# A change to a kernel

A Trainium2 kernel in Tile. Each change is traced through the code before it is run; then its result is given, and at the end why.

## The inputs

From the reference program:

~~~python
D_MODEL = 1024
BATCH = 1
SEQ = 1024
DEPTH = 2
N_EVEN = (DEPTH + 1) // 2
N_ODD = DEPTH // 2
CHUNK = 128
EPS = 1e-6
F32 = jnp.float32
RET_HEADS = 4
RET_DK = 256
RET_DV = 256
RET_QK = RET_HEADS * RET_DK
RET_V = RET_HEADS * RET_DV
ROPE_BASE = 10000.0
SSD_INNER = D_MODEL
SSD_HEADDIM = 64
SSD_HEADS = SSD_INNER // SSD_HEADDIM
SSD_GROUPS = 2
SSD_HPG = SSD_HEADS // SSD_GROUPS
SSD_STATE = 128
SSD_CONV = 4
SSD_CONV_CH = SSD_INNER + 2 * SSD_GROUPS * SSD_STATE
IN_SIZES = (RET_QK, RET_QK, RET_V, RET_V, SSD_INNER, SSD_CONV_CH, SSD_HEADS)
IN_PROJ = sum(IN_SIZES)
MIX_WIDTH = RET_V + SSD_INNER
S5_GROUP = 16
S5_GROUPS = D_MODEL // S5_GROUP
S5_STATE = 64
D_FF = 4 * D_MODEL
kernel_name = "hybrid_retention_ssd_s5_trunk"
~~~

The reference program's inputs, by name, type and shape:

~~~text
x: float32 [1, 1024, 1024]
pre_mix_norm: float32 [2, 1024]
post_mix_norm: float32 [2, 1024]
pre_mlp_norm: float32 [2, 1024]
post_mlp_norm: float32 [2, 1024]
w_in: float32 [1, 1024, 6672]
conv_w: float32 [1, 4, 1536]
conv_b: float32 [1, 1536]
dt_bias: float32 [1, 16]
a_log: float32 [1, 16]
d_ssd: float32 [1, 16]
ssd_norm: float32 [1, 1024]
w_out: float32 [1, 2048, 1024]
lam_re: float32 [1, 64, 64]
lam_im: float32 [1, 64, 64]
log_step: float32 [1, 64]
b_re: float32 [1, 64, 64, 16]
b_im: float32 [1, 64, 64, 16]
c_re: float32 [1, 64, 16, 64]
c_im: float32 [1, 64, 16, 64]
d_s5: float32 [1, 1024]
w_glu_a: float32 [1, 1024, 1024]
w_glu_b: float32 [1, 1024, 1024]
w_up: float32 [2, 1024, 4096]
w_down: float32 [2, 4096, 1024]
~~~

## The kernel

This version passes the check below.

~~~python
from contextlib import ExitStack
import numpy as np
import concourse.bass as bass
import concourse.tile as tile
from concourse import mybir
F32 = mybir.dt.float32
F32R = mybir.dt.float32r
AF = mybir.ActivationFunctionType
ALU = mybir.AluOpType
D = 1024
L = 1024
NB = 512
EPS = 1e-6
MAGIC = 12582912.0
class Trunk:
    def __init__(self, tc, es, a, out, upto=99):
        self.tc, self.nc, self.a, self.out, self.upto = tc, tc.nc, a, out, upto
        self.n = 0
        self.ph = ""
        pool = lambda name, bufs, **k: es.enter_context(tc.tile_pool(name=name, bufs=bufs, **k))
        self.sb = pool("sb", 1)
        self.cp = pool("cp", 1)
        self.ps = pool("ps", 6, space=bass.MemoryType.PSUM)
        self.dr = pool("dr", 1, space=bass.MemoryType.DRAM)
        self.bufs = dict(
            raw=2, whi=3, wlo=3, hT=1, hTl=1, acc=4, xt=2, p2=16, q2=10, nat=8, xc=6, xr=2, tmp=2, lm=2,
            xx=2, ret=2, kz=2, sml=12, dtt=10, wB=1, rope=2, junk=1,
        )
        self.sides = []
        self.psbufs = dict(mm=6, side=2)
    def T(self, tag, shape, dt=F32):
        self.n += 1
        return self.sb.tile(shape, dt, tag=tag, name=f"{tag}_{self.n}", bufs=self.bufs[tag])
    def P(self, tag="mm", shape=(128, 512)):
        self.n += 1
        return self.ps.tile(list(shape), F32, tag=tag, name=f"{tag}{self.ph}_{self.n}", bufs=self.psbufs[tag])
    def C(self, shape, dt=F32):
        self.n += 1
        return self.cp.tile(shape, dt, tag=f"c{self.n}", name=f"c{self.n}")
    def load_const(self, name, shape):
        t = self.C(shape)
        self.nc.sync.dma_start(t, self.a[name])
        return t
    def bc(self, ap, shape):
        return ap.to_broadcast(shape)
    def push(self, gen, steps, span):
        s = [gen, span / steps, 0.0]
        self.sides.append(s)
        return s
    def step(self, s):
        try:
            next(s[0])
        except StopIteration:
            self.sides.remove(s)
    def tick(self, us):
        for s in list(self.sides):
            s[2] += us
            while s in self.sides and s[2] >= s[1]:
                s[2] -= s[1]
                self.step(s)
    def finish(self, *sides):
        for s in sides:
            while s in self.sides:
                self.step(s)
    def split(self, hi, lo, src):
        nc = self.nc
        nc.scalar.copy(hi, src)
        nc.vector.tensor_tensor(lo, src, hi.bitcast(F32), op=ALU.subtract)
    def chunk(self, src):
        raw = self.T("raw", [128, 1024])
        self.nc.sync.dma_start(raw, src)
        r = []
        for i in range(2):
            hi, lo = self.T("whi", [128, 512], F32R), self.T("wlo", [128, 512], F32R)
            self.split(hi, lo, raw[:, i * 512 : i * 512 + 512])
            r.append((hi, lo))
        return r
    def mm3(self, out, lhs, rhs, first, last):
        mm = self.nc.tensor.matmul
        mm(out, lhs[0], rhs[0], start=first, stop=False)
        mm(out, lhs[0], rhs[1], start=False, stop=False)
        mm(out, lhs[1], rhs[0], start=False, stop=last)
    def col(self, src, acts):
        P = self.P()
        w = self.chunk(src)
        for k in range(8):
            s = slice((k % 4) * 128, (k % 4) * 128 + 128)
            hi, lo = w[k // 4]
            self.mm3(P, (hi[:, s], lo[:, s]), acts[k], k == 0, k == 7)
        self.tick(5.2)
        return P
    def row(self, srcs, acts):
        Ps = [self.P() for _ in range(4)]
        nk = 2 * len(srcs)
        for kc, src in enumerate(srcs):
            w = self.chunk(src)
            for kk in range(2):
                k = 2 * kc + kk
                for t in range(4):
                    s = slice(t * 128, t * 128 + 128)
                    self.mm3(Ps[t], (acts[k][0][:, s], acts[k][1][:, s]), w[kk], k == 0, k == nk - 1)
            self.tick(5.2)
        return Ps
    def pow_(self, out, x, e):
        self.nc.gpsimd.tensor_tensor(out, x, e, op=ALU.pow)
    def rstd(self, ss, scale, eps, post=1.0, w=1):
        g = self.nc.gpsimd
        v, r = self.T("sml", [128, w]), self.T("sml", [128, w])
        if isinstance(eps, float):
            g.tensor_scalar(v, ss, scale, eps, op0=ALU.mult, op1=ALU.add)
        else:
            g.tensor_tensor(v, ss, eps, op=ALU.add)
        self.pow_(r, v, self.neghalf[:, :w])
        if post != 1.0:
            g.tensor_scalar(r, r, post, None, op0=ALU.mult)
        return r
    def sumsq(self, src):
        junk = self.T("junk", list(src.shape), mybir.dt.bfloat16)
        ss = self.T("sml", [128, 1])
        self.nc.scalar.activation(junk, src, AF.Square, accum_out=ss)
        return ss
    def wB(self, name, i):
        t = self.T("wB", [128, 1024])
        self.nc.sync.dma_start(t, self.a[name][i : i + 1, :].partition_broadcast(128))
        return t
    def hT_new(self):
        hi, lo = self.T("hT", [128, 8, 512], F32R), self.T("hTl", [128, 8, 512], F32R)
        return hi, lo
    def prenorm_T(self, src, norm, i, hT):
        nc = self.nc
        w = self.wB(norm, i)
        hi, lo = self.hT_new()
        hT += [(hi[:, k], lo[:, k]) for k in range(8)]
        for t in range(4):
            x = self.T("xt", [128, 1024])
            nc.sync.dma_start(x, src(t))
            r = self.rstd(self.sumsq(x), 1.0 / D, EPS)
            nc.vector.scalar_tensor_tensor(x, x, r, w, op0=ALU.mult, op1=ALU.mult)
            for q in range(2):
                P = self.P("side")
                for k in range(4):
                    c = (4 * q + k) * 128
                    nc.tensor.transpose(P[:, k * 128 : k * 128 + 128], x[:, c : c + 128], self.ident)
                s = (slice(None), slice(4 * q, 4 * q + 4), slice(t * 128, t * 128 + 128))
                self.split(hi[s], lo[s], P.rearrange("p (k n) -> p k n", k=4))
            yield
    def postnorm(self, acc, res, norm, i, dst, fold=1.0):
        nc, g = self.nc, self.nc.gpsimd
        w = self.wB(norm, i)
        for t in range(4):
            h = self.T("xt", [128, 1024])
            nc.sync.dma_start(h, res(t))
            ss = [self.sumsq(y) for y in acc[t]]
            if len(ss) > 1:
                g.tensor_tensor(ss[0], ss[0], ss[1], op=ALU.add)
            r = self.rstd(ss[0], fold * fold / D, EPS, post=fold)
            n = D // len(acc[t])
            for q, y in enumerate(acc[t]):
                s = slice(q * n, q * n + n)
                nc.vector.scalar_tensor_tensor(y, y, r, w[:, s], op0=ALU.mult, op1=ALU.mult)
                nc.vector.tensor_tensor(h[:, s], h[:, s], y, op=ALU.add)
            nc.sync.dma_start(dst(t), h)
            yield
    def accumulate(self, acc, c, Ps, first):
        nc = self.nc
        for t in range(4):
            d = acc[t][:, c * 512 : c * 512 + 512]
            if first:
                nc.scalar.copy(d, Ps[t])
            else:
                nc.vector.tensor_tensor(d, Ps[t], d, op=ALU.add)
    def mlp(self, i, hT, before_last, hT_free):
        nc, a = self.nc, self.a
        acc = None
        for q in range(4):
            if q == 3:
                before_last()
            hid = []
            for f in range(8):
                P = self.col(a["w_up"][i, q * 8 + f], hT)
                r = self.T("tmp", [128, 512])
                nc.scalar.activation(r, P, AF.Relu)
                nc.vector.tensor_tensor(r, r, r, op=ALU.mult)
                hi, lo = self.T("p2", [128, 512], F32R), self.T("p2", [128, 512], F32R)
                self.split(hi, lo, r)
                hid.append((hi, lo))
            if q == 3:
                hT_free()
            if acc is None:
                acc = [self.T("acc", [128, 1024]) for _ in range(4)]
            for c in range(2):
                Ps = self.row([a["w_down"][i, c, q * 4 + kc] for kc in range(4)], hid)
                self.accumulate(acc, c, Ps, q == 0)
        return [[x] for x in acc]
    def mix0_setup(self):
        nc = self.nc
        self.R = [self.C([128, 512]) for _ in range(4)]
        self.S = [self.C([128, 512]) for _ in range(2)]
        self.halo = self.C([128, 12, 3])
        self.convw = self.load_const("convw", [128, 12, 5])
        self.zeta = self.load_const("zeta", [128, 4])
        self.decs = self.load_const("decs", [128, 4])
        self.epsx = self.load_const("epsx", [128, 4])
        self.ssdw = self.load_const("ssdw", [128, 8])
        hp = self.C([128, 3, 16])
        nc.sync.dma_start(hp, self.a["headp"].partition_broadcast(128))
        self.dtb = hp[:, 0]
        self.A = self.C([128, 16])
        self.pow_(self.A, self.ebase[:, :16], hp[:, 1])
        nc.vector.tensor_scalar(self.A, self.A, -1.0, None, op0=ALU.mult)
        self.Dh = self.C([128, 16])
        nc.vector.tensor_scalar(self.Dh, hp[:, 2], 0.5, None, op0=ALU.mult)
        self.cst = [self.dr.tile([16, 512], F32, tag=f"cst{b}", name=f"cst{b}") for b in range(2)]
    def dt_chain(self, b, hT, dd):
        nc, v = self.nc, self.nc.vector
        raw = self.T("raw", [128, 8, 16])
        nc.sync.dma_start(raw, self.a["w_dt"])
        hi, lo = self.T("whi", [128, 8, 16], F32R), self.T("wlo", [128, 8, 16], F32R)
        self.split(hi, lo, raw)
        P = self.P("side", (128, 64))
        for t in range(4):
            s = slice(t * 128, t * 128 + 128)
            for k in range(8):
                self.mm3(P[:, t * 16 : t * 16 + 16], (hT[k][0][:, s], hT[k][1][:, s]), (hi[:, k], lo[:, k]), k == 0, k == 7)
        N = lambda: self.T("dtt", [128, 4, 16])
        x, e, s, s2, p = N(), N(), N(), N(), N()
        v.tensor_tensor(x, P.rearrange("p (c h) -> p c h", c=4), self.dtb.unsqueeze(1).to_broadcast([128, 4, 16]), op=ALU.add)
        v.scalar_tensor_tensor(s, x, -1.0, x, op0=ALU.mult, op1=ALU.min)
        self.pow_(e, self.ebase.rearrange("p (c h) -> p c h", c=4), s)
        v.tensor_scalar(s, e, 2.0, None, op0=ALU.add)
        v.reciprocal(s, s)
        v.tensor_tensor(s, s, e, op=ALU.mult)
        v.tensor_tensor(s2, s, s, op=ALU.mult)
        v.tensor_scalar(p, s2, 1.0 / 19, None, op0=ALU.mult)
        for d in range(17, 1, -2):
            v.scalar_tensor_tensor(p, p, 1.0 / d, s2, op0=ALU.add, op1=ALU.mult)
        v.scalar_tensor_tensor(p, p, 1.0, s, op0=ALU.add, op1=ALU.mult)
        v.tensor_scalar(p, p, 2.0, None, op0=ALU.mult)
        dt = N()
        v.scalar_tensor_tensor(dt, x, 0.0, p, op0=ALU.max, op1=ALU.add)
        dA = N()
        v.tensor_tensor(dA, dt, self.A.unsqueeze(1).to_broadcast([128, 4, 16]), op=ALU.mult)
        dt2 = N()
        v.tensor_scalar(dt2, dt, 0.5, None, op0=ALU.mult)
        fl = lambda t: t.rearrange("p c h -> p (c h)")
        P = self.P("side", (128, 128))
        nc.tensor.matmul(P[:, 0:64], self.tri, fl(dA), start=True, stop=True)
        nc.tensor.matmul(P[:, 64:128], self.ones, fl(dA), start=True, stop=True)
        cs, dec, ecs, cdec = N(), N(), N(), N()
        v.tensor_copy(fl(cs), P[:, 0:64])
        v.tensor_tensor(fl(dec), P[:, 64:128], fl(cs), op=ALU.subtract)
        nc.scalar.activation(dec, dec, AF.Exp)
        nc.scalar.activation(ecs, cs, AF.Exp)
        nc.scalar.activation(fl(cdec), P[:, 64:128], AF.Exp)
        v.tensor_scalar(ecs, ecs, 0.5, None, op0=ALU.mult)
        P = self.P("side", (128, 512))
        for c in range(4):
            nc.tensor.matmul(P[:16, c * 128 : c * 128 + 128], dA[:, c], self.tri, start=True, stop=True)
        t = self.T("lm", [128, 512])
        nc.scalar.copy(t[:16], P[:16])
        nc.sync.dma_start(self.cst[b], t[:16])
        dd.update(dt2=dt2, cs=cs, dec=dec, ecs=ecs, cdec=cdec)
        yield
    def rotary(self, P1, P2, cos, sin):
        v = self.nc.vector
        o = [self.T("p2", [128, 512]) for _ in range(2)]
        for i, (Pa, Pb, op) in enumerate(((P1, P2, ALU.subtract), (P2, P1, ALU.add))):
            t = self.T("tmp", [128, 512])
            v.tensor_tensor(o[i], Pa, cos, op=ALU.mult)
            v.tensor_tensor(t, Pb, sin, op=ALU.mult)
            v.tensor_tensor(o[i], o[i], t, op=op)
        return o
    def ret_dense(self, b, p, hT, cos, sin):
        a = self.a
        V = []
        for P in self.row([a["win_row"][p, kc] for kc in range(4)], hT):
            t = self.T("p2", [128, 512])
            self.nc.scalar.copy(t, P)
            V.append(t)
        qk = []
        for h in range(2 * p, 2 * p + 2):
            q = self.rotary(self.col(a["win_col"][2 * h], hT), self.col(a["win_col"][2 * h + 1], hT), cos, sin)
            k = self.rotary(self.col(a["win_col"][8 + 2 * h], hT), self.col(a["win_col"][9 + 2 * h], hT), cos, sin)
            qk.append((q, k))
        return V, qk
    def ret_side(self, b, p, V, qk, out):
        nc, v, mm = self.nc, self.nc.vector, self.nc.tensor.matmul
        out += [self.T("nat", [128, 512]) for _ in range(4)]
        for hh in range(2):
            h = 2 * p + hh
            g = float((1.0 - 2.0 ** (-5.0 - h)) ** 128)
            q, k = qk[hh]
            for c in range(4):
                s = slice(c * 128, c * 128 + 128)
                first = b == 0 and c == 0
                vc = V[c][:, hh * 256 : hh * 256 + 256]
                P = self.P("side")
                for i in range(2):
                    mm(P[:, 0:128], k[i][:, s], q[i][:, s], start=i == 0, stop=i == 1)
                for i in range(2):
                    nc.tensor.transpose(P[:, 128 + i * 128 : 256 + i * 128], k[i][:, s], self.ident)
                sm = self.T("ret", [128, 128])
                v.scalar_tensor_tensor(sm, P[:, 0:128], self.decs[:, h : h + 1], self.tri, op0=ALU.mult, op1=ALU.mult)
                kz = self.T("kz", [128, 256])
                nc.scalar.activation(kz, P[:, 128:384], AF.Identity, scale=self.zeta[:, h : h + 1])
                Y = self.P("side", (128, 256))
                mm(Y, sm, vc, start=True, stop=first)
                if not first:
                    for i in range(2):
                        mm(Y, q[i][:, s], self.R[h][:, i * 256 : i * 256 + 256], start=False, stop=i == 1)
                if not (b == 1 and c == 3):
                    U = self.P("side")
                    for i in range(2):
                        mm(U[:, i * 256 : i * 256 + 256], kz[:, i * 128 : i * 128 + 128], vc, start=True, stop=True)
                    if first:
                        v.tensor_copy(self.R[h], U)
                    else:
                        v.scalar_tensor_tensor(self.R[h], self.R[h], g, U, op0=ALU.mult, op1=ALU.add)
                st, mv = self.T("sml", [128, 6]), self.T("sml", [128, 2])
                v.bn_stats(st, Y)
                v.bn_aggr(mv, st)
                r = self.rstd(mv[:, 1:2], 1.0, self.epsx[:, h : h + 1], post=0.5)
                v.tensor_scalar(out[c][:, hh * 256 : hh * 256 + 256], Y, mv[:, 0:1], r, op0=ALU.subtract, op1=ALU.mult)
                yield
    def gate(self, srcs, hT, ys):
        nc = self.nc
        for t, P in enumerate(self.row(srcs, hT)):
            th = self.T("tmp", [128, 512])
            nc.scalar.activation(th, P, AF.Tanh, scale=0.5)
            nc.vector.scalar_tensor_tensor(th, th, 1.0, P, op0=ALU.add, op1=ALU.mult)
            nc.vector.tensor_tensor(ys[t], ys[t], th, op=ALU.mult)
    def to_T(self, ys, r, scale=None):
        nc = self.nc
        for k in range(4):
            P = self.P("side")
            for t in range(4):
                nc.tensor.transpose(P[:, t * 128 : t * 128 + 128], ys[t][:, k * 128 : k * 128 + 128], self.ident)
            hi, lo = self.T("q2", [128, 512], F32R), self.T("q2", [128, 512], F32R)
            src = P.rearrange("p (n j) -> p j n", j=4)
            h3, l3 = (x.rearrange("p (j n) -> p j n", j=4) for x in (hi, lo))
            if scale is None:
                self.split(h3, l3, src)
            else:
                s = scale[:, k : k + 1]
                nc.scalar.activation(h3, src, AF.Identity, scale=s)
                nc.vector.scalar_tensor_tensor(l3, src, s, h3.bitcast(F32), op0=ALU.mult, op1=ALU.subtract)
            r.append((hi, lo))
            yield
    def out_part(self, part, yT, acc, first):
        for c in range(2):
            Ps = self.row([self.a["w_out"][c, 2 * part + kc] for kc in range(2)], yT)
            self.accumulate(acc, c, Ps, first)
    def conv(self, b, i, P):
        nc, v = self.nc, self.nc.vector
        xr = self.T("xr", [128, 515])
        if b == 0:
            nc.gpsimd.memset(xr[:, 0:3], 0.0)
        else:
            nc.gpsimd.tensor_copy(xr[:, 0:3], self.halo[:, i])
        nc.scalar.copy(xr[:, 3:515], P)
        if b == 0:
            nc.gpsimd.tensor_copy(self.halo[:, i], xr[:, 512:515])
        w = self.convw[:, i]
        o, th = self.T("xc", [128, 512]), self.T("tmp", [128, 512])
        v.tensor_scalar(o, xr[:, 0:512], w[:, 0:1], w[:, 4:5], op0=ALU.mult, op1=ALU.add)
        for j in range(1, 4):
            v.scalar_tensor_tensor(o, xr[:, j : j + 512], w[:, j : j + 1], o, op0=ALU.mult, op1=ALU.add)
        nc.scalar.activation(th, o, AF.Tanh, scale=0.5)
        v.scalar_tensor_tensor(o, th, 1.0, o, op0=ALU.add, op1=ALU.mult)
        return o
    def ssd_dense(self, b, g, hT):
        idx = [8 + g, 10 + g] + [4 * g + i for i in range(4)]
        r = [self.conv(b, i, self.col(self.a["win_col"][16 + i], hT)) for i in idx]
        return r[0], r[1], r[2:]
    def ssd_side(self, b, g, B, Cm, xs, dd, out):
        nc, v, mm = self.nc, self.nc.vector, self.nc.tensor.matmul
        out += [self.T("nat", [128, 512]) for _ in range(4)]
        S = self.S[g]
        for c in range(4):
            s = slice(c * 128, c * 128 + 128)
            first = b == 0 and c == 0
            hs = slice(8 * g, 8 * g + 8)
            per = lambda n: dd[n][:, c, hs].unsqueeze(2).to_broadcast([128, 8, 64])
            one = lambda n, h: dd[n][:, c, 8 * g + h : 8 * g + h + 1]
            v3 = lambda t: t.rearrange("p (h e) -> p h e", h=8)
            lm = self.T("lm", [128, 8, 128])
            nc.sync.dma_start(lm, self.cst[b][8 * g : 8 * g + 8, s].partition_broadcast(128))
            for h in range(8):
                v.tensor_scalar(lm[:, h], lm[:, h], one("cs", h), 0.0, op0=ALU.subtract, op1=ALU.min)
            nc.scalar.activation(lm, lm, AF.Exp)
            P = self.P("side")
            mm(P[:, 0:128], B[:, s], Cm[:, s], start=True, stop=True)
            nc.tensor.transpose(P[:, 128:256], B[:, s], self.ident)
            cb = self.T("ret", [128, 128])
            v.scalar_tensor_tensor(cb, P[:, 0:128], 0.25, self.tri, op0=ALU.mult, op1=ALU.mult)
            bt = self.T("kz", [128, 256])
            nc.scalar.activation(bt[:, 0:128], P[:, 128:256], AF.Copy, scale=0.5)
            v.tensor_tensor(lm, lm, cb.unsqueeze(1).to_broadcast([128, 8, 128]), op=ALU.mult)
            X = self.P("side")
            for i in range(4):
                nc.tensor.transpose(X[:, i * 128 : i * 128 + 128], xs[i][:, s], self.ident)
            xd = self.T("xx", [128, 512])
            v.tensor_tensor(v3(xd), v3(X), per("dt2"), op=ALU.mult)
            v.tensor_tensor(v3(out[c]), v3(X), self.Dh[:, hs].unsqueeze(2).to_broadcast([128, 8, 64]), op=ALU.mult)
            Y = self.P("side")
            for h in range(8):
                mm(Y[:, h * 64 : h * 64 + 64], lm[:, h], xd[:, h * 64 : h * 64 + 64], start=True, stop=True)
            v.tensor_tensor(out[c], Y, out[c], op=ALU.add)
            if not first:
                Y = self.P("side")
                mm(Y, Cm[:, s], S, start=True, stop=True)
                for h in range(8):
                    e = slice(h * 64, h * 64 + 64)
                    v.scalar_tensor_tensor(out[c][:, e], Y[:, e], one("ecs", h), out[c][:, e], op0=ALU.mult, op1=ALU.add)
            if not (b == 1 and c == 3):
                xw = self.T("xx", [128, 512])
                v.tensor_tensor(v3(xw), v3(xd), per("dec"), op=ALU.mult)
                U = self.P("side")
                mm(U, bt[:, 0:128], xw, start=True, stop=True)
                if first:
                    v.tensor_copy(S, U)
                else:
                    for h in range(8):
                        e = slice(h * 64, h * 64 + 64)
                        v.scalar_tensor_tensor(S[:, e], S[:, e], one("cdec", h), U[:, e], op0=ALU.mult, op1=ALU.add)
            yield
    def ssd_T(self, ys, g, yT):
        for t in range(4):
            r = self.rstd(self.sumsq(ys[t]), 0.25 / 512, EPS, post=0.5)
            self.nc.vector.tensor_scalar(ys[t], ys[t], r, None, op0=ALU.mult)
        yield
        yield from self.to_T(ys, yT, self.ssdw[:, 4 * g : 4 * g + 4])
    def mix0(self, b, hT, hT_free):
        nc, a = self.nc, self.a
        cos, sin = self.T("rope", [128, 512]), self.T("rope", [128, 512])
        nc.sync.dma_start(cos, a["cos"][:, b * NB : b * NB + NB])
        nc.sync.dma_start(sin, a["sin"][:, b * NB : b * NB + NB])
        rows = lambda i: [a["win_row"][i, kc] for kc in range(4)]
        dd = {}
        yr, ys, yrT, ysT = ([[], []] for _ in range(4))
        V, qk = self.ret_dense(b, 0, hT, cos, sin)
        dt = self.push(self.dt_chain(b, hT, dd), 1, 5)
        ret = self.push(self.ret_side(b, 0, V, qk, yr[0]), 16, 31)
        xbc = self.ssd_dense(b, 0, hT)
        self.finish(ret, dt)
        ssd = self.push(self.ssd_side(b, 0, *xbc, dd, ys[0]), 4, 75)
        self.gate(rows(2), hT, yr[0])
        tr = self.push(self.to_T(yr[0], yrT[0]), 4, 20)
        V, qk = self.ret_dense(b, 1, hT, cos, sin)
        self.finish(tr)
        acc = [self.T("acc", [128, 1024]) for _ in range(4)]
        self.out_part(0, yrT[0], acc, True)
        self.finish(ssd)
        ret = self.push(self.ret_side(b, 1, V, qk, yr[1]), 16, 50)
        self.gate(rows(4), hT, ys[0])
        tr = self.push(self.ssd_T(ys[0], 0, ysT[0]), 5, 20)
        xbc = self.ssd_dense(b, 1, hT)
        self.finish(ret, tr)
        ssd = self.push(self.ssd_side(b, 1, *xbc, dd, ys[1]), 4, 40)
        self.gate(rows(3), hT, yr[1])
        self.out_part(2, ysT[0], acc, False)
        self.finish(ssd)
        tr = self.push(self.to_T(yr[1], yrT[1]), 4, 20)
        self.gate(rows(5), hT, ys[1])
        hT_free()
        self.finish(tr)
        tr = self.push(self.ssd_T(ys[1], 1, ysT[1]), 5, 15)
        self.out_part(1, yrT[1], acc, False)
        self.finish(tr)
        self.out_part(3, ysT[1], acc, False)
        return [[x] for x in acc]
    def exp_(self, out, x, t):
        v = self.nc.vector
        self.pow_(out, self.ebase[:, : out.shape[-1]], x)
        e32 = float(np.float32(np.e))
        v.tensor_scalar(t, x, float(1.0 - np.log(np.float64(e32))), 1.0, op0=ALU.mult, op1=ALU.add)
        v.tensor_tensor(out, out, t, op=ALU.mult)
    def cmul(self, orr, oi, xr, xi, ar, ai, t, conj=False):
        v = self.nc.vector
        v.tensor_tensor(orr, xr, ar, op=ALU.mult)
        v.tensor_tensor(t, xi, ai, op=ALU.mult)
        v.tensor_tensor(orr, orr, t, op=ALU.add if conj else ALU.subtract)
        v.tensor_tensor(oi, xi, ar, op=ALU.mult)
        v.tensor_tensor(t, xr, ai, op=ALU.mult)
        v.tensor_tensor(oi, oi, t, op=ALU.subtract if conj else ALU.add)
    def s5_params(self):
        nc, v, a, mm = self.nc, self.nc.vector, self.a, self.nc.tensor.matmul
        tt, ts = v.tensor_tensor, v.tensor_scalar
        M, A_, S_ = ALU.mult, ALU.add, ALU.subtract
        lam = self.T("ret", [128, 3, 32])
        nc.sync.dma_start(lam, a["lam"])
        big = self.T("xx", [128, 16, 32])
        it = iter(range(16))
        N = lambda: big[:, next(it)]
        lr, dl, mag, th, k, t, s, c, p, q, ar, ai = (N() for _ in range(12))
        ts(lr, lam[:, 0], -1e-4, None, op0=ALU.min)
        li = lam[:, 1]
        self.exp_(dl, lam[:, 2], t)
        tt(k, lr, dl, op=M)
        self.exp_(mag, k, t)
        tt(th, li, dl, op=M)
        ts(k, th, float(1 / (2 * np.pi)), MAGIC, op0=M, op1=A_)
        ts(k, k, MAGIC, None, op0=S_)
        c1, c2 = 6.28125, 0.0019340515136718750
        for x in (c1, c2, float(2 * np.pi - c1 - c2)):
            v.scalar_tensor_tensor(th, k, -x, th, op0=M, op1=A_)
        ts(th, th, 0.25, None, op0=M)
        tt(t, th, th, op=M)
        def poly(o, cs):
            ts(o, t, cs[0], None, op0=M)
            for x in cs[1:]:
                v.scalar_tensor_tensor(o, o, x, t, op0=A_, op1=M)
        poly(s, [1 / 362880, -1 / 5040, 1 / 120, -1 / 6])
        v.scalar_tensor_tensor(s, s, 1.0, th, op0=A_, op1=M)
        poly(c, [-1 / 3628800, 1 / 40320, -1 / 720, 1 / 24, -1 / 2])
        ts(c, c, 1.0, None, op0=A_)
        def double(s, c):
            tt(p, s, s, op=M)
            v.scalar_tensor_tensor(s, s, 2.0, c, op0=M, op1=M)
            ts(c, p, -2.0, 1.0, op0=M, op1=A_)
        double(s, c)
        double(s, c)
        tt(ar, mag, c, op=M)
        tt(ai, mag, s, op=M)
        double(s, c)
        double(s, c)
        par = self.C([128, 3, 32])
        self.r4 = par[:, 0]
        tt(mag, mag, mag, op=M)
        tt(self.r4, mag, mag, op=M)
        self.zc = par[:, 1:3]
        cr, ci, den, nr = (N() for _ in range(4))
        tt(p, lr, lr, op=M)
        tt(q, li, li, op=M)
        tt(den, p, q, op=A_)
        v.reciprocal(den, den)
        ts(nr, ar, 1.0, None, op0=S_)
        self.cmul(cr, ci, nr, ai, lr, li, t, conj=True)
        tt(cr, cr, den, op=M)
        tt(ci, ci, den, op=M)
        dcol = self.T("ret", [128, 32])
        nc.sync.dma_start(dcol, a["dcol"])
        self.s5m = self.dr.tile([8, 128, 5, 512], F32, tag="s5m", name="s5m")
        self.s5t = self.dr.tile([8, 128, 2, 516], F32, tag="s5t", name="s5t")
        bc = lambda col, Q: col[:, 4 * Q : 4 * Q + 4].unsqueeze(2).to_broadcast([128, 4, 32])
        yield
        for Q in range(8):
            src = self.T("xx", [128, 4, 4, 32])
            nc.sync.dma_start(src, a["s5bc"][Q])
            aR, aI = bc(ar, Q), bc(ai, Q)
            tq = self.T("ret", [128, 4, 32])
            br, bi = (self.T("xc", [128, 4, 4, 32]) for _ in range(2))
            self.cmul(br[:, :, 3], bi[:, :, 3], src[:, 0], src[:, 1], bc(cr, Q), bc(ci, Q), tq)
            for j in (2, 1, 0):
                self.cmul(br[:, :, j], bi[:, :, j], br[:, :, j + 1], bi[:, :, j + 1], aR, aI, tq)
            kr, ki = (self.T("lm", [128, 4, 5, 32]) for _ in range(2))
            nc.scalar.copy(kr[:, :, 0], src[:, 2])
            nc.scalar.activation(ki[:, :, 0], src[:, 3], AF.Copy, scale=-1.0)
            for n in range(4):
                self.cmul(kr[:, :, n + 1], ki[:, :, n + 1], kr[:, :, n], ki[:, :, n], aR, aI, tq, conj=True)
            yield
            b0r, b0i = (self.T("xc", [128, 4, 4, 32]) for _ in range(2))
            nc.scalar.copy(b0r, br[:, :, 3:4].to_broadcast([128, 4, 4, 32]))
            nc.scalar.copy(b0i, bi[:, :, 3:4].to_broadcast([128, 4, 4, 32]))
            P = self.P("side", (128, 4, 4, 32))
            fl = lambda x: x.rearrange("p a b -> p (a b)")
            for x in range(4):
                mm(fl(P[:, x]), fl(b0r[:, x]), fl(kr[:, x, 0:4]), start=True, stop=False)
                mm(fl(P[:, x]), fl(b0i[:, x]), fl(ki[:, x, 0:4]), start=False, stop=True)
            tz = self.T("xc", [128, 4, 4, 32])
            nc.gpsimd.memset(tz, 0.0)
            for j in range(4):
                r = slice(j * 32, j * 32 + 32)
                nc.scalar.copy(tz[r, :, j:4], P[r, :, 0 : 4 - j])
            for x in range(4):
                v.scalar_tensor_tensor(fl(tz[:, x]), self.ident, dcol[:, 4 * Q + x : 4 * Q + x + 1], fl(tz[:, x]), op0=M, op1=A_)
            for i, y in enumerate((br, bi)):
                P = self.P("side")
                for x in range(4):
                    nc.tensor.transpose(P[:, x * 128 : x * 128 + 128], fl(y[:, x]), self.ident)
                z = self.T("xc", [128, 512])
                nc.scalar.copy(z, P)
                nc.sync.dma_start(self.s5m[Q, :, i], z)
            nc.sync.dma_start(self.s5m[Q, :, 2], tz.rearrange("p a b c -> p (a b c)"))
            for i, y in enumerate((kr, ki)):
                nc.sync.dma_start(self.s5m[Q, :, 3 + i].rearrange("p (a b c) -> p a b c", a=4, b=4), y[:, :, 1:5])
            yield
            e = [self.T("q2", [128, 4, 129]) for _ in range(2)]
            tq = self.T("xc", [128, 4, 64])
            for i in range(2):
                nc.gpsimd.memset(e[i][:, :, 0:1], 1.0 - i)
                v.tensor_copy(e[i][:, :, 1], (c, s)[i][:, 4 * Q : 4 * Q + 4])
            for n in (1, 2, 4, 8, 16, 32, 64):
                x = [e[i][:, :, 1 : n + 1] for i in range(2)]
                o = [e[i][:, :, n + 1 : 2 * n + 1] for i in range(2)]
                w = [e[i][:, :, n : n + 1].to_broadcast([128, 4, n]) for i in range(2)]
                self.cmul(o[0], o[1], x[0], x[1], w[0], w[1], tq[:, :, 0:n])
            for i in range(2):
                nc.sync.dma_start(self.s5t[Q, :, i], e[i].rearrange("p a b -> p (a b)"))
            yield
    def s5(self, b, src, out):
        nc, v, mm = self.nc, self.nc.vector, self.nc.tensor.matmul
        w = self.wB("pre_mix_norm", 1)
        hn = [self.T("nat", [128, 4, 4, 32]) for _ in range(8)]
        for j in range(4):
            x = self.T("xt", [128, 1024])
            nc.sync.dma_start(x, src(j))
            r = self.rstd(self.sumsq(x), 1.0 / D, EPS)
            for Q in range(8):
                s = slice(Q * 128, Q * 128 + 128)
                r3 = lambda t: t.rearrange("p (a c) -> p a c", a=4)
                v.scalar_tensor_tensor(hn[Q][:, :, j], r3(x[:, s]), r, r3(w[:, s]), op0=ALU.mult, op1=ALU.mult)
            yield
        for Q in range(8):
            e = [self.T("q2", [128, 4, 129]) for _ in range(2)]
            for i in range(2):
                nc.sync.dma_start(e[i].rearrange("p a b -> p (a b)"), self.s5t[Q, :, i])
            m = [self.T("q2", [128, 4, 128]) for _ in range(5)]
            for i in range(5):
                nc.sync.dma_start(m[i].rearrange("p a b -> p (a b)"), self.s5m[Q, :, i])
            P = self.P("side")
            for x in range(4):
                nc.tensor.transpose(P[:, x * 128 : x * 128 + 128], hn[Q][:, x].rearrange("p j c -> p (j c)"), self.ident)
            u = self.T("xc", [128, 4, 128])
            nc.scalar.copy(u, P.rearrange("p (a n) -> p a n", a=4))
            B = [self.P("side", (128, 4, 128)) for _ in range(2)]
            for i in range(2):
                for x in range(4):
                    mm(B[i][:, x], m[i][:, x], u[:, x], start=True, stop=True)
            yield
            W = [self.T("xc", [128, 4, 128]) for _ in range(2)]
            t = self.T("xc", [128, 4, 128])
            ec = [e[i][:, :, 1:129] for i in range(2)]
            self.cmul(W[0], W[1], B[0], B[1], ec[0], ec[1], t, conj=True)
            Z = [self.T("rope", [128, 4, 129]) for _ in range(2)]
            for i in range(2):
                if b == 0:
                    nc.gpsimd.memset(Z[i][:, :, 0:1], 0.0)
                else:
                    v.tensor_copy(Z[i][:, :, 0], self.zc[:, i, 4 * Q : 4 * Q + 4])
                for x in range(4):
                    r4 = self.r4[:, 4 * Q + x : 4 * Q + x + 1].to_broadcast([128, 128])
                    v.tensor_tensor_scan(Z[i][:, x, 1:129], r4, W[i][:, x], Z[i][:, x, 0:1], op0=ALU.mult, op1=ALU.add)
            if b == 0:
                last = lambda y: y[:, :, 128]
                z = [self.zc[:, i, 4 * Q : 4 * Q + 4] for i in range(2)]
                ts = self.T("sml", [128, 4])
                self.cmul(z[0], z[1], last(Z[0]), last(Z[1]), last(e[0]), last(e[1]), ts)
            yield
            X = [self.T("xc", [128, 4, 128]) for _ in range(2)]
            f = lambda y: y[:, :, 0:128]
            self.cmul(X[0], X[1], f(Z[0]), f(Z[1]), f(e[0]), f(e[1]), t)
            Y = self.P("side")
            Yv = Y.rearrange("p (j a c) -> p j a c", j=4, a=4)
            for x in range(4):
                mm(Yv[:, :, x], u[:, x], m[2][:, x], start=True, stop=False)
                mm(Yv[:, :, x], X[0][:, x], m[3][:, x], start=False, stop=False)
                mm(Yv[:, :, x], X[1][:, x], m[4][:, x], start=False, stop=True)
            y = self.T("nat", [128, 512])
            k = float(np.sqrt(2 / np.pi))
            nc.scalar.activation(y, Y, AF.Square)
            v.tensor_scalar(y, y, 0.044715 * k, k, op0=ALU.mult, op1=ALU.add)
            v.tensor_tensor(y, y, Y, op=ALU.mult)
            nc.scalar.activation(y, y, AF.Tanh)
            v.scalar_tensor_tensor(y, y, 1.0, Y, op0=ALU.add, op1=ALU.mult)
            out.append(y)
            yield
    def glu(self, ys):
        nc, a = self.nc, self.a
        yT = []
        for y in ys:
            P = self.P("side")
            for j in range(4):
                s = slice(j * 128, j * 128 + 128)
                nc.tensor.transpose(P[:, s], y[:, s], self.ident)
            hi, lo = self.T("p2", [128, 512], F32R), self.T("p2", [128, 512], F32R)
            self.split(hi, lo, P)
            yT.append((hi, lo))
        acc = [[] for _ in range(4)]
        for c in range(2):
            for t, P in enumerate(self.row([a["w_glu"][0, c, kc] for kc in range(4)], yT)):
                d = self.T("nat", [128, 512])
                acc[t].append(d)
                nc.scalar.copy(d, P)
            for t, P in enumerate(self.row([a["w_glu"][1, c, kc] for kc in range(4)], yT)):
                th = self.T("tmp", [128, 512])
                nc.scalar.activation(th, P, AF.Tanh, scale=0.25)
                nc.vector.scalar_tensor_tensor(acc[t][c], th, 1.0, acc[t][c], op0=ALU.add, op1=ALU.mult)
        return acc
    def run(self):
        nc, a = self.nc, self.a
        self.ident = self.load_const("ident", [128, 128])
        self.tri = self.load_const("tri", [128, 128])
        self.ones = self.C([128, 128])
        nc.gpsimd.memset(self.ones, 1.0)
        self.neghalf = self.C([128, 4])
        nc.gpsimd.memset(self.neghalf, -0.5)
        self.ebase = self.C([128, 64])
        nc.gpsimd.memset(self.ebase, float(np.float32(np.e)))
        D2 = lambda n: self.dr.tile([L, D], F32, tag=n, name=n)
        h1, h2, h3 = D2("h1"), D2("h2"), D2("h3")
        x, out = a["x"], self.out
        seq = lambda t, b: (lambda j: t[b * NB + j * 128 : b * NB + j * 128 + 128, :])
        str4 = lambda t, b: (lambda j: t[b * NB : b * NB + NB, :].rearrange("(n j) d -> j n d", j=4)[j])
        self.mix0_setup()
        pre = lambda src, n, i, hT, span=40: self.push(self.prenorm_T(src, n, i, hT), 4, span)
        post = lambda acc, res, n, i, dst, fold=1.0: self.push(self.postnorm(acc, res, n, i, dst, fold), 4, 30)
        none = lambda: None
        H = [[] for _ in range(6)]
        p = {}
        def free(key, *args):
            def f():
                p[key] = pre(*args)
            return f
        self.ph = ".mix0"
        self.finish(pre(seq(x, 0), "pre_mix_norm", 0, H[0]))
        acc = self.mix0(0, H[0], free(1, seq(x, 1), "pre_mix_norm", 0, H[1]))
        n0 = post(acc, str4(x, 0), "post_mix_norm", 0, seq(h1, 0))
        self.finish(p[1])
        self.ph = ".mix1"
        acc = self.mix0(1, H[1], free(2, seq(h1, 0), "pre_mlp_norm", 0, H[2]))
        n1 = post(acc, str4(x, 1), "post_mix_norm", 0, seq(h1, 1))
        self.finish(p[2])
        if self.upto == 1:
            self.finish(n1)
            for b in range(2):
                for t in range(4):
                    y = self.T("xt", [128, 1024])
                    nc.sync.dma_start(y, seq(h1, b)(t))
                    nc.sync.dma_start(str4(out, b)(t), y)
            return
        self.ph = ".mlp00"
        params = self.push(self.s5_params(), 25, 280)
        acc = self.mlp(0, H[2], none, free(3, seq(h1, 1), "pre_mlp_norm", 0, H[3]))
        n0 = post(acc, seq(h1, 0), "post_mlp_norm", 0, seq(h2, 0))
        self.finish(p[3], params)
        y = [[], []]
        gl = {}
        def s5_start(b):
            gl["s5"] = self.push(self.s5(b, seq(h2, b), y[b]), 28, 200)
        def s5_end(b, last):
            def f():
                if "s5" not in gl:
                    s5_start(b)
                self.finish(gl["s5"])
                acc = self.glu(y[b])
                gl["n"] = post(acc, seq(h2, b), "post_mix_norm", 1, last, 0.25)
            return f
        def after(n, b):
            yield
            self.finish(n)
            s5_start(b)
        dst3 = [str4(out, b) if self.upto == 3 else seq(h3, b) for b in range(2)]
        def free4():
            self.finish(gl["n"])
            p[4] = pre(seq(h3, 0), "pre_mlp_norm", 1, H[4])
        def free5():
            self.finish(gl["n"])
            p[5] = pre(seq(h3, 1), "pre_mlp_norm", 1, H[5])
        self.ph = ".mlp01"
        self.push(after(n0, 0), 2, 60)
        acc = self.mlp(0, H[3], s5_end(0, dst3[0]), free4)
        n1 = post(acc, seq(h1, 1), "post_mlp_norm", 0, seq(h2, 1))
        self.finish(p[4])
        self.ph = ".mlp10"
        del gl["s5"]
        self.push(after(n1, 1), 2, 60)
        acc = self.mlp(1, H[4], s5_end(1, dst3[1]), free5)
        if self.upto > 3:
            n0 = post(acc, seq(h3, 0), "post_mlp_norm", 1, str4(out, 0))
        self.finish(p[5])
        self.ph = ".mlp11"
        acc = self.mlp(1, H[5], none, none)
        if self.upto > 3:
            n1 = post(acc, seq(h3, 1), "post_mlp_norm", 1, str4(out, 1))
        self.finish(n0, n1)
def _cols(w):
    k, n = w.shape
    return np.ascontiguousarray(w.reshape(k // 128, 128, n // 128, 128).transpose(2, 1, 0, 3)).reshape(n // 128, 128, k)
def _rows(w):
    k, n = w.shape
    return np.ascontiguousarray(w.reshape(k // 256, 2, 128, n // 512, 512).transpose(3, 0, 2, 1, 4)).reshape(
        n // 512, k // 256, 128, 1024
    )
def _layout(i):
    i = {k: np.asarray(v) for k, v in i.items()}
    f = np.float32
    o = {"x": i["x"][0]}
    for n in ("pre_mix_norm", "post_mix_norm", "pre_mlp_norm", "post_mlp_norm"):
        o[n] = i[n]
    w = i["w_in"][0]
    o["win_col"] = np.concatenate([_cols(w[:, 0:2048]), _cols(w[:, 5120:6656])])
    o["win_row"] = _rows(w[:, 2048:5120])
    o["w_dt"] = w[:, 6656:].reshape(8, 128, 16).transpose(1, 0, 2)
    cw = np.concatenate([i["conv_w"][0], i["conv_b"]])
    o["convw"] = cw.reshape(5, 12, 128).transpose(2, 1, 0)
    o["ssdw"] = i["ssd_norm"][0].reshape(8, 128).T
    o["headp"] = np.stack([i["dt_bias"][0], i["a_log"][0], i["d_ssd"][0]])[None]
    o["w_out"] = _rows(i["w_out"][0])
    o["w_up"] = np.stack([_cols(u) for u in i["w_up"]])
    o["w_down"] = np.stack([_rows(u) for u in i["w_down"]])
    pr = lambda x: x[0].reshape(32, 128, *x.shape[3:]).swapaxes(0, 1)
    st = np.broadcast_to(i["log_step"][:, :, None], (1, 64, 64))
    o["lam"] = np.stack([pr(x) for x in (i["lam_re"], i["lam_im"], st)], 1)
    bc = np.zeros((4, 32, 2, 64, 2, 16), f)
    for n, x in enumerate((i["b_re"], i["b_im"], i["c_re"].swapaxes(2, 3), i["c_im"].swapaxes(2, 3))):
        for h in range(2):
            bc[n, :, h, :, h] = x[0].reshape(32, 2, 64, 16)[:, h]
    o["s5bc"] = bc.reshape(4, 8, 4, 128, 32).transpose(1, 3, 0, 2, 4)
    o["dcol"] = np.tile(i["d_s5"][0].reshape(32, 32), (1, 4)).T
    o["w_glu"] = np.stack([_rows(i["w_glu_a"][0]), _rows(i["w_glu_b"][0])])
    inv = np.power(f(10000.0), -np.arange(128, dtype=f) / f(128)).astype(f)
    ang = (np.arange(L, dtype=f)[None, :] * inv[:, None]).astype(np.float64)
    o["cos"], o["sin"] = np.cos(ang), np.sin(ang)
    n = np.arange(128, dtype=np.float64)
    g = 1.0 - 2.0 ** (-5.0 - np.arange(4))
    o["zeta"] = g[None, :] ** (127 - n[:, None]) / 16
    o["decs"] = g[None, :] ** (-(n[:, None] + 1)) / 16
    o["epsx"] = EPS * g[None, :] ** (-2 * (n[:, None] + 1))
    o["ident"] = np.eye(128)
    o["tri"] = np.triu(np.ones((128, 128)))
    return {k: np.ascontiguousarray(v, dtype=f) for k, v in o.items()}
def _program(arrays, **kw):
    import concourse.bacc as bacc
    nc = bacc.Bacc("TRN2", target_bir_lowering=False, num_devices=1)
    a = {n: nc.dram_tensor(f"in_{n}", v.shape, mybir.dt.from_np(v.dtype), kind="ExternalInput").ap() for n, v in arrays.items()}
    out = nc.dram_tensor("out_0", (L, D), F32, kind="ExternalOutput").ap()
    with tile.TileContext(nc) as tc, ExitStack() as es:
        Trunk(tc, es, a, out, **kw).run()
    return nc
def kernel(**inputs):
    from concourse.bass_utils import run_bass_kernel_spmd
    arrays = _layout(inputs)
    nc = _program(arrays)
    r = run_bass_kernel_spmd(nc, [{f"in_{n}": v for n, v in arrays.items()}], core_ids=[0])
    return r.results[0]["out_0"][None]
~~~

## The check

Each version is built for the chip and then run in the instruction-level simulator with its race detector on. The run must end, and the outputs must be finite and agree with the reference within bounds. A version can fail by a data race, a semaphore race, a deadlock, NaN or inf, wrong values, a read of memory that it has not written, or a refusal by the build. The simulator fills memory that was never written with NaN and refuses most reads of bytes that still belong to an earlier tile. Tile gives a tile its slot at its first write; tiles of one tag take their slots in the order in which the code first writes them, while other ready work may be reordered; a deadlock over slots is found when the kernel is built. The race detector takes semaphore waits and drains, with what follows from them, as order. Queue order serves between TensorE's matmuls and transposes, except in the row-tile case below; on another engine it does not order a compute instruction's write after an earlier compute instruction's read, whatever the distance. It also counts as data races, when nothing orders them, two engines on one PSUM bank and 32-partition quadrant, reads included; two matmuls from different row tiles of one tiling mode into one bank and quadrant; and two Pool instructions in which different Q7 cores both read or both write the same 16 partitions, the cores being counted from each operand's start partition. A wait on an engine's compute instruction covers its earlier compute instructions. Most reads of SBUF or PSUM bytes last written under another tensor's name are refused, padding included.

## Change 1, to the kernel above

~~~diff
--- before.py
+++ after.py
@@ -180,7 +180,7 @@
                 P = self.col(a["w_up"][i, q * 8 + f], hT)
                 r = self.T("tmp", [128, 512])
                 nc.scalar.activation(r, P, AF.Relu)
-                nc.vector.tensor_tensor(r, r, r, op=ALU.mult)
+                nc.scalar.activation(r, r, AF.Square)
                 hi, lo = self.T("p2", [128, 512], F32R), self.T("p2", [128, 512], F32R)
                 self.split(hi, lo, r)
                 hid.append((hi, lo))
@@ -253,13 +253,14 @@
         nc.scalar.activation(ecs, cs, AF.Exp)
         nc.scalar.activation(fl(cdec), P[:, 64:128], AF.Exp)
         v.tensor_scalar(ecs, ecs, 0.5, None, op0=ALU.mult)
+        v.tensor_scalar(cs, cs, -1.0, None, op0=ALU.mult)
         P = self.P("side", (128, 512))
         for c in range(4):
             nc.tensor.matmul(P[:16, c * 128 : c * 128 + 128], dA[:, c], self.tri, start=True, stop=True)
         t = self.T("lm", [128, 512])
         nc.scalar.copy(t[:16], P[:16])
         nc.sync.dma_start(self.cst[b], t[:16])
-        dd.update(dt2=dt2, cs=cs, dec=dec, ecs=ecs, cdec=cdec)
+        dd.update(dt2=dt2, ncs=cs, dec=dec, ecs=ecs, cdec=cdec)
         yield
     def rotary(self, P1, P2, cos, sin):
         v = self.nc.vector
@@ -362,8 +363,8 @@
             nc.gpsimd.tensor_copy(self.halo[:, i], xr[:, 512:515])
         w = self.convw[:, i]
         o, th = self.T("xc", [128, 512]), self.T("tmp", [128, 512])
-        v.tensor_scalar(o, xr[:, 0:512], w[:, 0:1], w[:, 4:5], op0=ALU.mult, op1=ALU.add)
-        for j in range(1, 4):
+        nc.scalar.activation(o, P, AF.Identity, scale=w[:, 3:4], bias=w[:, 4:5])
+        for j in range(3):
             v.scalar_tensor_tensor(o, xr[:, j : j + 512], w[:, j : j + 1], o, op0=ALU.mult, op1=ALU.add)
         nc.scalar.activation(th, o, AF.Tanh, scale=0.5)
         v.scalar_tensor_tensor(o, th, 1.0, o, op0=ALU.add, op1=ALU.mult)
@@ -386,8 +387,7 @@
             lm = self.T("lm", [128, 8, 128])
             nc.sync.dma_start(lm, self.cst[b][8 * g : 8 * g + 8, s].partition_broadcast(128))
             for h in range(8):
-                v.tensor_scalar(lm[:, h], lm[:, h], one("cs", h), 0.0, op0=ALU.subtract, op1=ALU.min)
-            nc.scalar.activation(lm, lm, AF.Exp)
+                nc.scalar.activation(lm[:, h], lm[:, h], AF.Exp, bias=one("ncs", h))
             P = self.P("side")
             mm(P[:, 0:128], B[:, s], Cm[:, s], start=True, stop=True)
             nc.tensor.transpose(P[:, 128:256], B[:, s], self.ident)
@@ -395,7 +395,7 @@
             v.scalar_tensor_tensor(cb, P[:, 0:128], 0.25, self.tri, op0=ALU.mult, op1=ALU.mult)
             bt = self.T("kz", [128, 256])
             nc.scalar.activation(bt[:, 0:128], P[:, 128:256], AF.Copy, scale=0.5)
-            v.tensor_tensor(lm, lm, cb.unsqueeze(1).to_broadcast([128, 8, 128]), op=ALU.mult)
+            v.scalar_tensor_tensor(lm, lm, 1.0, cb.unsqueeze(1).to_broadcast([128, 8, 128]), op0=ALU.min, op1=ALU.mult)
             X = self.P("side")
             for i in range(4):
                 nc.tensor.transpose(X[:, i * 128 : i * 128 + 128], xs[i][:, s], self.ident)
@@ -438,11 +438,11 @@
         rows = lambda i: [a["win_row"][i, kc] for kc in range(4)]
         dd = {}
         yr, ys, yrT, ysT = ([[], []] for _ in range(4))
+        self.finish(self.push(self.dt_chain(b, hT, dd), 1, 5))
         V, qk = self.ret_dense(b, 0, hT, cos, sin)
-        dt = self.push(self.dt_chain(b, hT, dd), 1, 5)
         ret = self.push(self.ret_side(b, 0, V, qk, yr[0]), 16, 31)
         xbc = self.ssd_dense(b, 0, hT)
-        self.finish(ret, dt)
+        self.finish(ret)
         ssd = self.push(self.ssd_side(b, 0, *xbc, dd, ys[0]), 4, 75)
         self.gate(rows(2), hT, yr[0])
         tr = self.push(self.to_T(yr[0], yrT[0]), 4, 20)
~~~

### Trace

1. The hunks in order.
 - `mlp`: the square of `r` moves from VectorE to ScalarE `AF.Square`, in place. Tag "tmp", [128,512].
 - `dt_chain`: a VectorE multiply by -1.0 is added in place on `cs` (tag "dtt"). The key "cs" becomes "ncs".
 - `conv`: tap 3 and the bias become a ScalarE Identity activation reading PSUM `P` into `o` (tag "xc"). The loop runs j = 0, 1, 2.
 - `ssd_side`: eight VectorE subtract-min operations and one Exp become eight ScalarE Exp activations with bias `one("ncs", h)`.
 - `ssd_side`: the multiply by `cb` becomes `scalar_tensor_tensor` with a min against 1.0 first.
 - `mix0`: `dt_chain` runs to its end before `ret_dense`, and `finish(ret, dt)` becomes `finish(ret)`.

2. Square in `mlp`. `nc.scalar.activation(r, P, AF.Relu)` writes `r`, and `nc.scalar.activation(r, r, AF.Square)` reads and rewrites it at the same addresses. Is the read-after-write on one engine left open? Both operands are the same pool tile, so Tile records the dependency and emits the wait. `split` then reads `r` on ScalarE and VectorE, and both reads depend on the Square. The values are relu(P)²; the Trainium skill lists square under a 1 ULP generation budget. The operands are fp32 in SBUF, which ScalarE may read and write. This closes.

3. Sign and lifetime of `cs`. The writer is `v.tensor_copy(fl(cs), P[:, 0:64])`. Its readers before the negation are the `dec` subtraction and `nc.scalar.activation(ecs, cs, AF.Exp)`. Both are issued above the added line, so `dec` and `ecs` use positive-sign `cs`. The in-place write must follow the ScalarE read of `cs`; that is a cross-engine write-after-read on a tracked tile. Is any later use of the old name left? The only `one("cs", h)` was in the removed line, and the new line uses `one("ncs", h)`. The remaining keys are dt2, dec, ecs and cdec, all still filled. No KeyError follows.

4. Slots of "dtt", bufs 10. The chain allocates x, e, s, s2, p, dt, dA, dt2, cs, dec, ecs, cdec, twelve tiles. Tiles eleven and twelve take slots of tiles whose last reads are already issued: x ends at dt, and e ends at the multiply into s. The added operation creates no tile. At b=1 the later of the new tiles may need slots held by the five long-lived tiles of b=0. Those tiles' last readers are in `ssd_side(0, 1, ...)`, closed by `self.finish(ssd)` in the first `mix0`. All these readers precede the new chain in code order. No cycle arises.

5. Moving `dt_chain`. Who has written its inputs? `hT` for b=0 comes from the finished prenorm, and for b=1 `self.finish(p[1])` stands before the second `mix0`. `dtb`, `A` and `ebase` are set in `run` and `mix0_setup`. `finish` steps the generator to its yield and then to StopIteration, which removes it, so dropping `dt` from the later `finish` loses nothing. Its tags "raw" (2), "whi" and "wlo" (3), "lm" (2) and "side" (2) are each used and read inside the chain. The last "lm" read is the DMA into `cst[b]`. At b=1 the pending `n0` postnorm uses xt, sml, wB and junk, disjoint from these, and `finish(dt)` does not step it. `ret` is pushed at the same place with the same span, so its tick pattern is unchanged. This closes on the traced order.

6. `conv` arithmetic. `xr[:, 3:515]` holds `P`, so tap 3 is `xr[:, 3:515] * w[:, 3]`, equal to `P * w[:, 3:4]`. With bias `w[:, 4:5]`, `o` starts as tap 3 plus the bias. The loop then adds j=0 on `xr[:, 0:512]`, j=1 on `xr[:, 1:513]` and j=2 on `xr[:, 2:514]`. The four taps are each counted once; only the summation order differs. `convw` has five columns, so `3:4` and `4:5` are in bounds.

7. `conv` hazards. Does a second reader of the PSUM bank collide? Both readers, the `xr` copy and the new activation, are on ScalarE. The next TensorE owner of the "mm" slot must wait for the tile's release, which depends on every accessor. The first write of `o` passes from VectorE to ScalarE, but the "xc" tiles stay in code order: six per `ssd_dense`, bufs 6. For g=1 the earlier six were last read by `ssd_side(b, 0)`, closed by `finish(ssd)` before `ssd_dense(b, 1)`. Scale and bias are [128,1] pointer operands, which the Trainium skill's ScalarE page provides for ACTIVATE. No fault is shown.

8. The eight Exp activations. `lm` arrives by DMA as [128, 8, 128], with partition p holding `cs[l]` for each head h. `lm[:, h]` is [128,128], and the bias is `dd["ncs"][:, c, 8g+h : 8g+h+1]`, [128,1]. For h=0, h=4 and h=7 with g=1 the bias columns are 8, 12 and 15, inside 16. The result is exp(cs[l] - cs[p]), the same exponent as the old subtraction. The slices are disjoint in the free dimension, and the later VectorE read depends on all eight.

9. Removing the clamp before Exp. For l ≥ p, `dA` is negative, so the exponent is at most zero apart from rounding. For l < p it is positive, a sum of up to 127 terms dt·exp(a_log). Can it overflow fp32, near 88? The input ranges are not printed; an average term near 0.7 reaches it. So +inf in `lm` is possible in the masked triangle.

10. Where that inf goes. `cb` is exactly 0 for p > l, because `self.tri` is upper triangular. The new line applies `op0=ALU.min` with 1.0 first: min(inf, 1) = 1, then 1 · 0 = 0. Had the multiply come first, inf · 0 would give NaN; the order prevents it. For l ≥ p, min(exp(x), 1) equals exp(min(x, 0)) up to table error. No other reader sees `lm` between the Exp and this line, and TensorE's `mm(... lm[:, h] ...)` reads the clamped result. The stated requirement is finite outputs, which the line gives. Whether an inf in an intermediate tile is itself rejected is not settled by the printed check.

11. Legality of the new VectorE operation. in0 is `lm`, and in1 is `cb` broadcast with step 0 over heads, the view that the removed `tensor_tensor` took. Both are SBUF tiles starting at partition 0, so the different-quadrant hang condition does not apply. Writing `lm` over itself is element for element with the same pattern. `scalar_tensor_tensor` with two tensors and an immediate is legal.

12. Weighing. The changed formulas are algebraically equal, the renamed key has one reader, and no tag gains a tile. The riskiest access is the unclamped Exp on the masked half, whose overflow is conditional on the inputs. It is bounded by `op0=ALU.min` before `op1=ALU.mult`. The forecast is a pass, the remaining doubt being an inf noticed on the way.

Verdict before the run: it passes the check (chance of passing: 66 in 100).

### Result

The version produced NaN or inf.

~~~text
NonfiniteError: dt.float32@lm_369_1697_set+768:[[1024, 128], [1, 128]]_acted has 225 nonfinite elements, 1.373291015625%
~~~

## Trying a fix

Steps 9 and 10 name the overflow and leave open whether an intermediate inf is rejected; the message answers. `lm_369_1697` at +768 is `lm[:, 6]` (6 · 128), with 225 nonfinite results of 16384. The exponent needs its bound before Exp; `ALU.min` with 1.0 comes too late.

~~~diff
--- before.py
+++ after.py
@@ -388,5 +388,7 @@
             nc.sync.dma_start(lm, self.cst[b][8 * g : 8 * g + 8, s].partition_broadcast(128))
             for h in range(8):
-                nc.scalar.activation(lm[:, h], lm[:, h], AF.Exp, bias=one("ncs", h))
+                nc.scalar.activation(lm[:, h], lm[:, h], AF.Identity, bias=one("ncs", h))
+            v.tensor_scalar(lm, lm, 0.0, None, op0=ALU.min)
+            nc.scalar.activation(lm, lm, AF.Exp)
             P = self.P("side")
             mm(P[:, 0:128], B[:, s], Cm[:, s], start=True, stop=True)
~~~

ScalarE still applies the eight per-head biases, and one VectorE minimum bounds every exponent at 0, so Exp stays near or below 1 and finite. No tile, slot or PSUM access is added. The new in-place ScalarE, VectorE, ScalarE sequence lies on one tracked tile. The remaining risk is a fault hidden behind this first error, perhaps in the moved `dt_chain` or the `conv` activation; a pass is more likely. Chance of passing: 88 in 100.

The patched version passed the check.

The run confirms that bounding the exponent before Exp removes the nonfinite result and that the rest of change 1 passes with it; the patched version was not run on a chip. The patch cures the overflow. It gives up the fusion of bias and Exp in one activation and returns one VectorE pass over `lm`. The later `op0=ALU.min` with 1.0 stays, now largely redundant.

## Why change 1 failed

The check lists "NaN or inf" among the failures without limiting it to the outputs, so an intermediate tile counts. Before the change, `op1=ALU.min` with 0.0 bounded each exponent ahead of the Exp. By the code, a chip would likely give min(inf, 1) · 0 = 0 in the masked half, and then only the check would object.

The trace in hindsight. Step 10 read the check too narrowly. It showed that the product is finite and took finite outputs as the stated requirement, although the check does not confine "NaN or inf" to outputs.

Step 9 had the mechanism, but treated the overflow as a mere possibility because the input ranges are not printed. The old line `one("cs", h), 0.0, op0=ALU.subtract, op1=ALU.min` guarded exactly those places, and nothing in change 1 replaced it ahead of the Exp.

Step 12 therefore gave too little weight to the one fault found when it called the late min a bound on the Exp. That min bounds only what the multiply receives; the patched version puts a bound of 0 on the exponent itself.

To carry over. When a clamp moves from before an Exp to after it, check the range of the Exp's own output, masked elements included, because a check that tests the Exp's result sees the inf before any later min removes it.
